# A change to a kernel

A Trainium2 kernel in Tile. Each change is traced through the code before it is run; then its result is given, and at the end why.

## The reference

~~~python
import jax, jax.numpy as jnp
from jax import lax
import numpy as np
D_MODEL = 1024
BATCH = 1
SEQ = 1024
DEPTH = 1
CHUNK = 64
N_META = 16
Q_BLOCK = 128
EPS = 1e-6
NEG_INF = -1e30
ROPE_BASE = 10000.0
FOX_HEADS = 8
FOX_HEAD_DIM = D_MODEL // (2 * FOX_HEADS)
FOX_WIDTH = FOX_HEADS * FOX_HEAD_DIM
MLA_HEADS = 8
MLA_NOPE_DIM = 64
MLA_ROPE_DIM = 32
MLA_V_DIM = D_MODEL // (2 * MLA_HEADS)
MLA_Q_RANK = D_MODEL // 4
MLA_KV_RANK = D_MODEL // 8
MLA_QK_DIM = MLA_NOPE_DIM + MLA_ROPE_DIM
MLA_WIDTH = MLA_HEADS * MLA_V_DIM
D_MIX = FOX_WIDTH + MLA_WIDTH
IN_SPLITS = (FOX_WIDTH, FOX_WIDTH, FOX_WIDTH, FOX_HEADS, FOX_WIDTH,
             MLA_Q_RANK, MLA_KV_RANK, MLA_ROPE_DIM, MLA_WIDTH)
D_IN = sum(IN_SPLITS)
kernel_name = "hybrid_fox_mla_parallel_heads"
def _rmsnorm(x, g):
    xf = x.astype(jnp.float32)
    r = lax.rsqrt(jnp.mean(xf * xf, axis=-1, keepdims=True) + EPS)
    return (xf * r * g.astype(jnp.float32)).astype(x.dtype)
def _rope(x, cos, sin):
    half = x.shape[-1] // 2
    x1, x2 = x[..., :half], x[..., half:]
    c, s = cos[None, :, None, :], sin[None, :, None, :]
    return jnp.concatenate([x1 * c - x2 * s, x1 * s + x2 * c], axis=-1)
def _chunk_id(p):
    return jnp.where(p < N_META, 0, 1 + (p - N_META) // CHUNK)
def _chunk_end(p):
    if p < N_META:
        return N_META
    return N_META + ((p - N_META) // CHUNK + 1) * CHUNK
def _block_sweep(q, k, v, scale, key_end, mask_and_bias):
    L = q.shape[1]
    outs = []
    for q0 in range(0, L, Q_BLOCK):
        kend = key_end(q0)
        s = jnp.einsum('bqhd,bkhd->bhqk', q[:, q0:q0 + Q_BLOCK], k[:, :kend]).astype(jnp.float32) * scale
        s = mask_and_bias(s, q0, kend)
        p = jax.nn.softmax(s, axis=-1).astype(v.dtype)
        outs.append(jnp.einsum('bhqk,bkhd->bqhd', p, v[:, :kend]))
    return jnp.concatenate(outs, axis=1)
def _layer(x, norm_pre, norm_post, w_in, b_f, q_norm, w_uq, kv_norm, w_ukv, w_out, cos, sin):
    B, L, _ = x.shape
    h = _rmsnorm(x, norm_pre)
    proj = h @ w_in
    (fq, fk, fv, f_logit, f_gate, c_q, c_kv, k_r, m_gate) = jnp.split(
        proj, np.cumsum(IN_SPLITS)[:-1].tolist(), axis=-1)
    fq = fq.reshape(B, L, FOX_HEADS, FOX_HEAD_DIM)
    fk = fk.reshape(B, L, FOX_HEADS, FOX_HEAD_DIM)
    fv = fv.reshape(B, L, FOX_HEADS, FOX_HEAD_DIM)
    log_f = jax.nn.log_sigmoid((f_logit + b_f).astype(jnp.float32))
    cum = jnp.cumsum(log_f, axis=1).transpose(0, 2, 1)
    def fox_mask_bias(s, q0, kend):
        qpos = q0 + jnp.arange(Q_BLOCK)
        kpos = jnp.arange(kend)
        decay = cum[:, :, q0:q0 + Q_BLOCK, None] - cum[:, :, None, :kend]
        return jnp.where(kpos[None, :] <= qpos[:, None], s + decay, NEG_INF)
    fox = _block_sweep(fq, fk, fv, FOX_HEAD_DIM ** -0.5,
                       lambda q0: q0 + Q_BLOCK, fox_mask_bias)
    fox = fox.reshape(B, L, FOX_WIDTH) * jax.nn.silu(f_gate)
    q = (_rmsnorm(c_q, q_norm) @ w_uq).reshape(B, L, MLA_HEADS, MLA_QK_DIM)
    q = jnp.concatenate([q[..., :MLA_NOPE_DIM], _rope(q[..., MLA_NOPE_DIM:], cos, sin)], axis=-1)
    kv = (_rmsnorm(c_kv, kv_norm) @ w_ukv).reshape(B, L, MLA_HEADS, MLA_NOPE_DIM + MLA_V_DIM)
    k_nope, mv = kv[..., :MLA_NOPE_DIM], kv[..., MLA_NOPE_DIM:]
    k_rope = _rope(k_r[:, :, None, :], cos, sin)
    k = jnp.concatenate([k_nope, jnp.broadcast_to(k_rope, (B, L, MLA_HEADS, MLA_ROPE_DIM))], axis=-1)
    def mla_mask(s, q0, kend):
        cq = _chunk_id(q0 + jnp.arange(Q_BLOCK))
        ck = _chunk_id(jnp.arange(kend))
        return jnp.where(ck[None, :] <= cq[:, None], s, NEG_INF)
    mla = _block_sweep(q, k, mv, MLA_QK_DIM ** -0.5,
                       lambda q0: min(L, _chunk_end(q0 + Q_BLOCK - 1)), mla_mask)
    mla = mla.reshape(B, L, MLA_WIDTH) * jax.nn.silu(m_gate)
    y = jnp.concatenate([fox, mla], axis=-1) @ w_out
    return x + _rmsnorm(y, norm_post)
def setup_inputs(seed: int = 0) -> dict:
    key = jax.random.key(seed)
    ks = jax.random.split(key, 14)
    n = jax.random.normal
    f32 = jnp.float32
    return {
        "x": n(ks[0], (BATCH, SEQ, D_MODEL), f32),
        "meta": n(ks[1], (N_META, D_MODEL), f32),
        "norm_pre": 1.0 + 0.05 * n(ks[2], (DEPTH, D_MODEL), f32),
        "norm_post": 1.0 + 0.05 * n(ks[3], (DEPTH, D_MODEL), f32),
        "w_in": n(ks[4], (DEPTH, D_MODEL, D_IN), f32) * D_MODEL ** -0.5,
        "b_f": 2.0 + 0.5 * n(ks[5], (DEPTH, FOX_HEADS), f32),
        "q_norm": 1.0 + 0.05 * n(ks[6], (DEPTH, MLA_Q_RANK), f32),
        "w_uq": n(ks[7], (DEPTH, MLA_Q_RANK, MLA_HEADS * MLA_QK_DIM), f32) * MLA_Q_RANK ** -0.5,
        "kv_norm": 1.0 + 0.05 * n(ks[8], (DEPTH, MLA_KV_RANK), f32),
        "w_ukv": n(ks[9], (DEPTH, MLA_KV_RANK, MLA_HEADS * (MLA_NOPE_DIM + MLA_V_DIM)), f32) * MLA_KV_RANK ** -0.5,
        "w_out": n(ks[10], (DEPTH, D_MIX, D_MODEL), f32) * D_MIX ** -0.5,
    }
def reference(x, meta, norm_pre, norm_post, w_in, b_f, q_norm, w_uq, kv_norm, w_ukv, w_out):
    B, S, D = x.shape
    L = S + N_META
    Lp = ((L + Q_BLOCK - 1) // Q_BLOCK) * Q_BLOCK
    h = jnp.concatenate([
        jnp.broadcast_to(meta.astype(x.dtype)[None], (B, N_META, D)),
        x,
        jnp.zeros((B, Lp - L, D), x.dtype)], axis=1)
    pos = jnp.arange(Lp, dtype=jnp.float32)
    inv_freq = ROPE_BASE ** (-jnp.arange(0, MLA_ROPE_DIM, 2, dtype=jnp.float32) / MLA_ROPE_DIM)
    ang = pos[:, None] * inv_freq[None, :]
    cos, sin = jnp.cos(ang).astype(x.dtype), jnp.sin(ang).astype(x.dtype)
    for l in range(DEPTH):
        h = _layer(h, norm_pre[l], norm_post[l], w_in[l], b_f[l], q_norm[l], w_uq[l],
                   kv_norm[l], w_ukv[l], w_out[l], cos, sin)
    return h[:, N_META:N_META + S]
_drawn_inputs = setup_inputs
def setup_inputs(seed=0):
    import zlib
    import numpy as np
    out = dict(_drawn_inputs(seed))
    spreads = {}
    factors = {'q_norm': 5.054, 'kv_norm': 3.14}
    for name, (base, spread) in spreads.items():
        noise = np.random.default_rng([zlib.crc32(name.encode()), seed]).standard_normal(out[name].shape)
        drawn = base * np.exp(spread * noise) if base else spread * noise
        out[name] = __import__('jax').numpy.asarray(drawn.astype(out[name].dtype))
    for name, factor in factors.items():
        out[name] = (out[name] * factor).astype(out[name].dtype)
    return out
~~~

## The kernel

This version passes the check below. Parts that the changes do not touch are left out, as marked.

~~~python
from collections import deque
from contextlib import ExitStack
import concourse.bass as bass
import concourse.tile as tile
from concourse import mybir
from concourse._compat import with_exitstack
from concourse.masks import make_identity
F32 = mybir.dt.float32
F32R = mybir.dt.float32r
BF16 = mybir.dt.bfloat16
F16 = mybir.dt.float16
AF = mybir.ActivationFunctionType
ALU = mybir.AluOpType
AX = mybir.AxisListType
PSUM = bass.MemoryType.PSUM
DRAM = bass.MemoryType.DRAM
P = 128
D = 1024
S = 1024
NM = 16
L = NM + S
NC = D // P
NT = S // P
H = 8
HD = 64
EPS = 1e-6
# ... lines 27 to 30 left out
COL_FQ, COL_FK, COL_FV, COL_F, COL_FG = 0, 512, 1024, 1536, 1544
COL_CQ, COL_CKV, COL_KR, COL_MG = 2056, 2312, 2440, 2472
@with_exitstack
def hybrid_kernel(ctx, tc, x, meta, norm_pre, norm_post, w_in, b_f, q_norm, w_uq, kv_norm, w_ukv, w_out,
                  rope_nat, rope_q, out):
    nc = tc.nc
    V, A, G, T, SY = nc.vector, nc.scalar, nc.gpsimd, nc.tensor, nc.sync
    def pool(name, bufs=1, space=None, side=None):
        kw = {}
        if space is not None:
            kw["space"] = space
        if side is not None:
            kw["side"] = side
        st = ExitStack()
        return st.enter_context(tc.tile_pool(name=name, bufs=bufs, **kw)), st
    dram, dram_st = pool("dram", space=DRAM)
    ctx.enter_context(dram_st)
    nat_d = dram.tile([NT + 1, P, 512], F32, name="nat_d")
    og_d = dram.tile([8, P, S], F32, name="og_d")
    mg_d = dram.tile([4, P, S], F32, name="mg_d")
    cum_d = dram.tile([2, H, L], F32, name="cum_d")
    y_d = dram.tile([NT, P, D], F32, name="y_d")
    const, const_st = pool("const")
    ctx.enter_context(const_st)
    ident = const.tile([P, P], F32, name="ident")
    make_identity(nc, ident)
    ident16 = const.tile([P, P], BF16, name="ident16")
    V.tensor_copy(ident16, ident)
    tri = const.tile([P, P], BF16, name="tri")
    G.memset(tri, 0.0)
    G.affine_select(tri, tri, pattern=[[-1, P]], compare_op=ALU.is_ge, fill=MASKED, base=0, channel_multiplier=1)
    blk = const.tile([P, 64], BF16, name="blk")
    G.memset(blk, 0.0)
    G.memset(blk[0:64, :], MASKED)
    zo = const.tile([P, 2], F32, name="zo")
    G.memset(zo, 0.0)
    G.memset(zo[64:65, 1:2], 1.0)
# ... lines 68 to 75 stand in the diff
    SY.dma_start(gkv, kv_norm[0].rearrange("(c p) -> p c", p=P), allow_slow_non_contiguous=True)
    bf = const.tile([H, 1], F32, name="bf")
# ... lines 78 to 153 stand in the diff
                c = 4 * g + k
# ... lines 155 to 200 stand in the diff
        V.tensor_scalar(zt[:, c0 : c0 + n * P], pf[0:H, k0 : k0 + n, :], bf, None, ALU.add)
    na = cu.tile([H, L], F32, name="na")
    V.scalar_tensor_tensor(na, zt, -1.0, zt, ALU.mult, ALU.min)
    ee = cu.tile([H, L], F32, name="ee")
    A.activation(ee, na, AF.Exp)
    uu = cu.tile([H, L], F32, name="uu")
    V.tensor_scalar(uu, ee, 1.0, None, ALU.add)
    lu = cu.tile([H, L], F32, name="lu")
    A.activation(lu, uu, AF.Ln)
    V.scalar_tensor_tensor(ee, uu, 1.0, ee, ALU.subtract, ALU.subtract)
    A.activation(uu, lu, AF.Exp, scale=-1.0)
    V.tensor_tensor(ee, ee, uu, ALU.mult)
    V.tensor_tensor(lu, lu, ee, ALU.subtract)
    V.scalar_tensor_tensor(lu, zt, 0.0, lu, ALU.min, ALU.subtract)
    V.memset(uu, 1.0)
    V.tensor_tensor_scan(na, uu, lu, 0.0, ALU.mult, ALU.add)
    chi = cu.tile([H, L], F32R, name="chi")
    clo = cu.tile([H, L], F32R, name="clo")
    A.mul(chi, na, -1.0)
# ... lines 220 to 241 stand in the diff
    ps_g, ps_g_st = pool("ps_g", bufs=2, space=PSUM)
# ... lines 243 to 249 stand in the diff
        G.memset(PH[k][:, 0:96], 0.0)
    ST = [[at.tile([P, L], F32R, name=f"st{b}{k}") for k in range(4)] for b in range(2)]
    bg = deque()
    bg_done = [0.0]
    bg_total = [0.0]
    def bg_add(cost, fn):
        bg.append((cost, fn))
        bg_total[0] += cost
    def bg_run(frac):
        while bg and bg_done[0] + 0.5 * bg[0][0] <= frac * bg_total[0]:
            c, fn = bg.popleft()
            fn()
            bg_done[0] += c
    def bg_flush():
        while bg:
# ... lines 265 to 272 stand in the diff
        unit_no[0] += 1
        s2 = ps_s.tile([P, 2, 512], F32, name="s2", tag="s2")
        pieces = []
        for b, (p0, p1, k0) in enumerate(((112, 512, 0), (512, 1024, 400))):
            p1 = min(p1, 112 + W)
            if p0 < p1:
                pieces.append((s2[:, b, p0 - 512 * b : p1 - 512 * b], k0, p1 - p0))
        if i == NT - 1:
            s3 = ps_g.tile([P, 512], F32, name="s3", tag="g")
            pieces.append((s3[:, 0:P], 912, P))
        for pi, (o, k0, w) in enumerate(pieces):
            last = pi == len(pieces) - 1
            for q, (sta, mov, rows) in enumerate(passes):
                T.matmul(o, sta[0:rows, i * P : (i + 1) * P], mov[0:rows, k0 : k0 + w],
                         start=q == 0, stop=q == len(passes) - 1 and not last)
            if last:
                T.matmul(o[:, w - mask_w : w], ident16, mask, start=False, stop=True)
        sf = s2.rearrange("p a b -> p (a b)")
        nb = at.tile([P, 2], F32, name="nb", tag="nb", bufs=4)
        pr = at.tile([P, L], F32, name="pr", tag="pr", bufs=2)
        if i < NT - 1:
            V.tensor_reduce(nb[:, 0:1], sf[:, 112 : 112 + W], AX.X, ALU.max, negate=True)
            A.activation(pr[:, 0:W], sf[:, 112 : 112 + W], AF.Exp, bias=nb[:, 0:1], accum_out=sums[:, i : i + 1])
        else:
            V.tensor_reduce(nb[:, 0:1], sf[:, 112:1024], AX.X, ALU.max, negate=True)
            V.tensor_reduce(nb[:, 1:2], s3[:, 0:P], AX.X, ALU.max, negate=True)
            V.tensor_tensor(nb[:, 0:1], nb[:, 0:1], nb[:, 1:2], ALU.min)
            A.activation(pr[:, 0:912], sf[:, 112:1024], AF.Exp, bias=nb[:, 0:1], accum_out=sums[:, i : i + 1])
            A.activation(pr[:, 912:L], s3[:, 0:P], AF.Exp, bias=nb[:, 0:1], accum_out=sums[:, NT : NT + 1])
        ph = PH[u % NPH]
        A.activation(ph[:, 112 : 112 + W], pr[:, 0:W], AF.Copy, scale=PSCALE)
# ... lines 304 to 318 stand in the diff
    def drain(keep):
        while len(pending) > keep:
            pending.popleft()()
    def head_end(onat, hh, sums):
        def fn():
            V.tensor_tensor(sums[:, NT - 1 : NT], sums[:, NT - 1 : NT], sums[:, NT : NT + 1], ALU.add)
            rs = at.tile([P, NT], F32, name="rs", tag="rs", bufs=2)
            V.reciprocal(rs, sums[:, 0:NT])
            V.tensor_scalar(rs, rs, 0.5 / PSCALE, None, ALU.mult)
            o = onat[:, :, hh * HD : (hh + 1) * HD]
            G.tensor_tensor(o, o, rs.unsqueeze(2).to_broadcast([P, NT, HD]), ALU.mult)
        return fn
    def pair_end(onat, gate, pr_i):
        def half(z):
            def fn():
                ps = ps_g.tile([P, 512], F32, name="pso", tag="g")
                for k in range(4):
                    T.transpose(ps[:, k * P : (k + 1) * P], onat[:, 4 * z + k, :], ident)
                og = at.tile([P, 512], F32, name="og", tag="og", bufs=2)
                V.tensor_tensor(og, ps, gate[:, z * 512 : (z + 1) * 512], ALU.mult)
                G.dma_start(og_d[pr_i][:, z * 512 : (z + 1) * 512], og)
            return fn
# ... lines 341 to 354 stand in the diff
        def fn():
            last()
            for e in ends:
                e()
# ... lines 359 to 373 stand in the diff
        for c in range(NC):
# ... lines 375 to 380 stand in the diff
        fill(K2, 64, 128, L, 0)
    def fox_proj(h):
        QS, KS, Q2, K2 = ST[h % 2]
        w = []
        def load():
            w.append(load_w(((COL_FQ + h * HD, HD), (COL_FK + h * HD, HD))))
            G.dma_start(K2[64:65, :], cum_d[0][h : h + 1, :])
            G.dma_start(K2[96:97, :], cum_d[1][h : h + 1, :])
        def group(c0, n):
            def fn():
                ps = ps_g.tile([P, 512], F32, name="psq", tag="g")
                chan_group(ps, w[0], c0, n)
                q0 = max(c0, NM)
                qs = slice(q0 - NM, c0 + n - NM)
                pq = ps[0:64, q0 - c0 : n]
                pk = ps[64:128, 0:n]
                ks = slice(c0, c0 + n)
                A.activation(QS[0:64, qs], pq, AF.Copy, scale=0.125)
                A.activation(Q2[0:64, qs], pq, AF.Copy, scale=0.125)
                A.copy(KS[0:64, ks], pk)
                A.copy(KS[64:128, ks], pk)
                V.scalar_tensor_tensor(QS[64:128, qs], pq, 0.125, QS[0:64, qs].bitcast(F32), ALU.mult, ALU.subtract)
                V.tensor_tensor(K2[0:64, ks], pk, KS[0:64, ks].bitcast(F32), ALU.subtract)
            return fn
        return [load], [(n / 1040.0 * 10.4, group(c0, n)) for c0, n in CHUNKS]
    def gate_proj(col, gate, dst=None):
        w = []
        def load():
            w.append(load_w(((col, P),)))
        def group(c0, n):
# ... lines 411 to 417 stand in the diff
                    G.dma_start(dst[:, c0 : c0 + n], gate[:, c0 : c0 + n])
            return fn
        return [load], [(5.2, group(c0, n)) for c0, n in HALVES]
    def start(job):
        for f in job[0]:
            f()
        return job[1]
    for _, g in start(fox_proj(0)):
        g()
    onat = gate = None
    for h in range(H):
        pr_i, hh = divmod(h, 2)
        jobs = []
        if hh == 0:
            onat = at.tile([P, NT, P], F32, name="onat", tag="onat", bufs=1)
            gate = at.tile([P, S], F32, name="gate", tag="gate", bufs=1)
        if h < H - 1:
            jobs.append(fox_proj(h + 1))
# ... lines 436 to 449 stand in the diff
    ctx.enter_context(mp_st)
    pp, pp_st = pool("pp", side="right")
    cqh = mp.tile([P, 2, S], F32R, name="cqh")
    cql = mp.tile([P, 2, S], F32R, name="cql")
    ckh = mp.tile([P, L], F32R, name="ckh")
    ckl = mp.tile([P, L], F32R, name="ckl")
    rq_t = mp.tile([P, S], F32, name="rq_t")
    SY.dma_start(rq_t, rope_q)
    KS3 = [(ST[0][2], ST[0][3]), (ST[1][2], ST[1][3]),
           (mp.tile([P, L], F32R, name="kh2"), mp.tile([P, L], F32R, name="kl2"))]
    for t in range(NT + 1):
        nt = pp.tile([P, 448], F32, name="nt", tag="ntm", bufs=2)
        G.dma_start(nt, nat_d[t][:, 0:448])
        ps = ps_g.tile([P, 512], F32, name="psn", tag="g")
        cols = (256, 320) if t == 0 else (0, 128, 256, 320)
        for k, c0 in enumerate(cols):
            T.transpose(ps[:, k * P : (k + 1) * P], nt[:, c0 : c0 + P], ident)
        if t > 0:
            cs = slice((t - 1) * P, t * P)
            pv = ps[:, 0:256].rearrange("p (c k) -> p c k", c=2)
            A.copy(cqh[:, :, cs], pv)
            V.tensor_tensor(cql[:, :, cs], pv, cqh[:, :, cs].bitcast(F32), ALU.subtract)
            kc = slice(NM + (t - 1) * P, NM + t * P)
            a, b, n = 256, 384, P
        else:
            kc = slice(0, NM)
            a, b, n = 112, 240, NM
        A.copy(ckh[:, kc], ps[:, a : a + n])
        V.tensor_tensor(ckl[:, kc], ps[:, a : a + n], ckh[:, kc].bitcast(F32), ALU.subtract)
        for kh, kl in KS3:
            A.copy(kh[64:128, kc], ps[64:128, b : b + n])
            V.tensor_tensor(kl[64:128, kc], ps[64:128, b : b + n], kh[64:128, kc].bitcast(F32), ALU.subtract)
    wkr = pp.tile([P, 2, H, HD], F32, name="wkr")
    wkh = mp.tile([P, 2, H, HD], F32R, name="wkh")
    wkl = mp.tile([P, 2, H, HD], F32R, name="wkl")
    wkv = w_ukv[0].rearrange("p (h k d) -> p k h d", k=2, d=HD)
# ... lines 486 to 492 stand in the diff
    ckm_l = pp.tile([P, P], F32R, name="ckm_l")
    for m, src in ((ckm_h, ckh), (ckm_l, ckl)):
        fill(m, 0, P, 96, 0)
        V.tensor_copy(m[:, 96:112], src[:, 0:NM].bitcast(F32))
        V.tensor_copy(m[:, 112:128], src[:, 0:NM].bitcast(F32))
    for t in range(NT + 1):
        ps = ps_g.tile([P, 512], F32, name="psv", tag="g")
        if t == 0:
            sh, sl = ckm_h, ckm_l
        else:
            sh, sl = ckh[:, NM + (t - 1) * P : NM + t * P], ckl[:, NM + (t - 1) * P : NM + t * P]
# ... lines 504 to 511 stand in the diff
    wqv = w_uq[0].rearrange("(c p) (h e) -> p c h e", p=P, e=96)
    def mla_q(h):
# ... lines 514 to 527 stand in the diff
                hi, lo = w[0]
                ps = ps_g.tile([P, 512], F32, name="psq", tag="g")
                for c in range(2):
                    T.matmul(ps, hi[:, c, :], cqh[:, c, c0 : c0 + n], start=c == 0, stop=False)
                    T.matmul(ps, hi[:, c, :], cql[:, c, c0 : c0 + n], start=False, stop=False)
                    T.matmul(ps, lo[:, c, :], cqh[:, c, c0 : c0 + n], start=False, stop=c == 1)
                qt = mp.tile([P, 512], F32, name="qt", tag="qt", bufs=1)
                V.tensor_tensor(qt, ps, rq_t[:, c0 : c0 + n], ALU.mult)
                A.copy(QH[:, c0 : c0 + n], qt)
                G.tensor_tensor(QL[:, c0 : c0 + n], qt, QH[:, c0 : c0 + n].bitcast(F32), ALU.subtract)
            return fn
        return [load], [(1.3, group(c0, n)) for c0, n in HALVES]
    def mla_k(pair):
        def group(c0, n):
            def fn():
                ps = ps_g.tile([P, 512], F32, name="psk", tag="g")
                hi, lo = wkhf[:, 0, pair * P : (pair + 1) * P], wklf[:, 0, pair * P : (pair + 1) * P]
                T.matmul(ps[:, 0:n], hi, ckh[:, c0 : c0 + n], start=True, stop=False)
                T.matmul(ps[:, 0:n], hi, ckl[:, c0 : c0 + n], start=False, stop=False)
                T.matmul(ps[:, 0:n], lo, ckh[:, c0 : c0 + n], start=False, stop=True)
                for b in range(2):
                    src = ps[64 * b : 64 * b + 64, 0:n]
                    kh, kl = KS3[(2 * pair + b) % 3]
                    A.copy(kh[0:64, c0 : c0 + n], src)
                    V.tensor_tensor(kl[0:64, c0 : c0 + n], src, kh[0:64, c0 : c0 + n].bitcast(F32), ALU.subtract)
            return fn
        return [(0.45, group(c0, n)) for c0, n in CHUNKS]
    wo_v = w_out[0].rearrange("(c p) n -> p c n", p=P)
    def load_wo(c, n0, n1):
        raw = mo.tile([P, 512], F32, name="wor", tag="wor", bufs=1)
        hi = mo.tile([P, 512], F32R, name="woh", tag="woh", bufs=8)
        G.dma_start(raw, wo_v[:, c, n0:n1])
        A.copy(hi, raw)
        lo = mo.tile([P, 512], F32R, name="wol", tag="wol", bufs=8)
        G.tensor_tensor(lo, raw, hi.bitcast(F32), ALU.subtract)
        return hi, lo
    def load_og(t, c0):
        raw = mo.tile([P, 4, P], F32, name="ogr", tag="ogr", bufs=1)
        hi = mo.tile([P, 4, P], F32R, name="ogh", tag="ogh", bufs=2)
        for c in range(4):
            G.dma_start(raw[:, c, :], og_d[c0 + c][:, t * P : (t + 1) * P])
        A.copy(hi, raw)
        lo = mo.tile([P, 4, P], F32R, name="ogl", tag="ogl", bufs=2)
        G.tensor_tensor(lo, raw, hi.bitcast(F32), ALU.subtract)
        return hi, lo
    def out_group(ps, og, wos):
        hi, lo = og
        for c in range(4):
            wh, wl = wos[c]
            T.matmul(ps, hi[:, c, :], wh, start=c == 0, stop=False)
            T.matmul(ps, hi[:, c, :], wl, start=False, stop=False)
            T.matmul(ps, lo[:, c, :], wh, start=False, stop=c == 3)
    wo_cur = {}
    def fox_out(t):
        og = []
        def load():
            og.append(load_og(t, 0))
        def group(z):
            def fn():
# ... lines 587 to 590 left out
                ys = mp.tile([P, 512], F32, name="ys", tag="ys", bufs=1)
                V.tensor_copy(ys, ps)
                G.dma_start(y_d[t][:, z * 512 : (z + 1) * 512], ys)
# ... lines 594 to 597 left out
    for h in range(H):
        p4, hh = divmod(h, 2)
        if hh == 0:
            onat = at.tile([P, NT, P], F32, name="onatm", tag="onat", bufs=1)
            gate = at.tile([P, S], F32, name="gatem", tag="gate", bufs=1)
            G.dma_start(gate, mg_d[p4])
        if h < H - 1:
            for cost, g in start(mla_q(h + 1)):
                bg_add(cost, g)
        ld, gs = fox_out(h)
        ld()
        for cost, g in gs:
            bg_add(cost, g)
        if hh == 1 and h < H - 1:
            for cost, g in mla_k(p4 + 1):
                bg_add(cost, g)
        QH, QL = ST[h % 2][0:2]
        KH, KL = KS3[h % 3]
        run_head(h, hh, ((QH, KH, P), (QL, KH, P), (QH, KL, P)), blk, 64, onat,
                 pair_end(onat, gate, 4 + p4) if hh else [])
    drain(0)
    at_st.close()
    fin, fin_st = pool("fin", side="left")
    ctx.enter_context(fin_st)
    gpost = fin.tile([P, D], F32, name="gpost")
    SY.dma_start(gpost, norm_post[0:1, :].to_broadcast([P, D]))
    wos = [[load_wo(4 + c, z * 512, z * 512 + 512) for c in range(4)] for z in range(2)]
    for t in range(NT):
        og = load_og(t, 4)
        y1 = fin.tile([P, D], F32, name="y1", tag="y1", bufs=2)
        G.dma_start(y1, y_d[t])
        xr = fin.tile([P, D], F32, name="xr", tag="xr", bufs=2)
        G.dma_start(xr, x[0, t * P : (t + 1) * P, :])
        for z in range(2):
            ps = ps_g.tile([P, 512], F32, name="psy", tag="g")
            out_group(ps, og, wos[z])
# ... lines 634 to 646 stand in the diff
_INS = ['x', 'meta', 'norm_pre', 'norm_post', 'w_in', 'b_f', 'q_norm', 'w_uq', 'kv_norm', 'w_ukv', 'w_out']
def _rope_tables():
    import numpy as np
    pos = np.arange(L, dtype=np.float32)
    inv = (10000.0 ** (-np.arange(0, 32, 2, dtype=np.float64) / 32.0)).astype(np.float32)
    ang = (pos[:, None] * inv[None, :]).astype(np.float64)
    c, s = np.cos(ang).astype(np.float32), np.sin(ang).astype(np.float32)
    nat = np.concatenate([c, c, -s, s], axis=1)
    first = np.zeros((P, 64), np.float32)
    first[96:112] = nat[:NM]
    first[112:128] = nat[:NM]
    nat = np.concatenate([first[None], nat[NM:].reshape(NT, P, 64)], axis=0)
    ct, st = c[NM:].T, s[NM:].T
    q = np.concatenate([np.ones((64, S), np.float32), ct, ct, -st, st], axis=0)
    return np.ascontiguousarray(nat), np.ascontiguousarray(q)
def kernel(**inputs):
    import numpy as _np
    import concourse.bacc as _bacc
    from concourse.bass_utils import run_bass_kernel_spmd as _run
    nc = _bacc.Bacc("TRN2", target_bir_lowering=False, num_devices=1)
    arrays, args = {}, []
    nat, q = _rope_tables()
    for name, a in [(n, inputs[n]) for n in _INS] + [("rope_nat", nat), ("rope_q", q)]:
        a = _np.ascontiguousarray(a)
        arrays[f"in_{name}"] = a
        args.append(nc.dram_tensor(f"in_{name}", a.shape, mybir.dt.from_np(a.dtype), kind="ExternalInput").ap())
    o = nc.dram_tensor("out_0", (1, S, D), F32, kind="ExternalOutput").ap()
    with tile.TileContext(nc) as tc:
        hybrid_kernel(tc, *args, o)
    r = _run(nc, [arrays], core_ids=[0])
    return r.results[0]["out_0"]
~~~

## The check

Each version is built for the chip and then run in the instruction-level simulator with its race detector on. The run must end, and the outputs must be finite and agree with the reference within bounds. A version can fail by a data race, a semaphore race, a deadlock, NaN or inf, wrong values, a read of memory that it has not written, or a refusal by the build. The simulator fills memory that was never written with NaN and refuses most reads of bytes that still belong to an earlier tile. Tile gives a tile its slot at its first write; tiles of one tag take their slots in the order in which the code first writes them, while other ready work may be reordered; a deadlock over slots is found when the kernel is built.

## Change 1, to the kernel above

~~~diff
--- before.py
+++ after.py
@@ -68,8 +68,8 @@
     G.memset(zo[96:97, 1:2], 1.0)
     def fill(t, p0, p1, n, k):
         V.tensor_copy(t[p0:p1, 0:n], zo[p0:p1, k : k + 1].to_broadcast([p1 - p0, n]))
-    gpre = const.tile([P, NC], F32, name="gpre")
-    SY.dma_start(gpre, norm_pre[0].rearrange("(c p) -> p c", p=P), allow_slow_non_contiguous=True)
+    eps_t = const.tile([P, 1], F32, name="eps_t")
+    G.memset(eps_t, EPS)
     gq = const.tile([P, 2], F32, name="gq")
     SY.dma_start(gq, q_norm[0].rearrange("(c p) -> p c", p=P), allow_slow_non_contiguous=True)
     gkv = const.tile([P, 1], F32, name="gkv")
@@ -78,76 +78,82 @@
     SY.dma_start(bf, b_f[0].rearrange("(h o) -> h o", o=1), allow_slow_non_contiguous=True)
     V_pool, V_st = pool("vp", side="left")
     ctx.enter_context(V_st)
-    Vt = V_pool.tile([P, NT + 1, H, 3, HD], BF16, name="Vt")
+    Vt = V_pool.tile([P, NT + 1, H + 1, 3, HD], BF16, name="Vt")
     xt_pool, xt_st = pool("xt", side="right")
     xTh = xt_pool.tile([P, NC, L], F32R, name="xTh")
     xTl = xt_pool.tile([P, NC, L], F32R, name="xTl")
     fw, fw_st = pool("fw", bufs=2, side="right")
+    def split(raw, hi, lo, hi_eng, lo_eng):
+        if hi_eng is A:
+            A.copy(hi, raw)
+        else:
+            hi_eng.tensor_copy(hi, raw)
+        lo_eng.tensor_tensor(lo, raw, hi.bitcast(F32), ALU.subtract)
+    def rsqrt_mean(pl, ss, n, tag):
+        lg = pl.tile([P, n], F32, name="lg", tag=f"lg{tag}", bufs=2)
+        A.activation(lg, ss, AF.Ln, bias=eps_t)
+        r0 = pl.tile([P, n], F32, name="r0", tag=f"r0{tag}", bufs=2)
+        A.activation(r0, lg, AF.Exp, scale=-0.5)
+        v = pl.tile([P, n], F32, name="v", tag=f"v{tag}", bufs=2)
+        V.tensor_scalar(v, ss, EPS, -0.5, ALU.add, ALU.mult)
+        V.tensor_tensor(v, v, r0, ALU.mult)
+        V.tensor_tensor(v, v, r0, ALU.mult)
+        r = pl.tile([P, n], F32, name="r", tag=f"r{tag}", bufs=2)
+        V.scalar_tensor_tensor(r, v, 1.5, r0, ALU.add, ALU.mult)
+        return r
     a2, a2_st = pool("a2", side="left")
-    wraw, wraw_st = pool("wraw", bufs=4, side="left")
+    a1, a1_st = pool("a1", side="left")
     xa, xa_st = pool("xa", side="right")
     xs, xs_st = pool("xs", bufs=2, side="right")
-    a1, a1_st = pool("a1", side="right")
     ps_a, ps_a_st = pool("ps_a", bufs=4, space=PSUM)
-    ps_t, ps_t_st = pool("ps_t", bufs=4, space=PSUM)
+    ps_t, ps_t_st = pool("ps_t", bufs=2, space=PSUM)
     xTmh = xa.tile([P, NC, P], F32R, name="xTmh")
     xTml = xa.tile([P, NC, P], F32R, name="xTml")
     rnat = xa.tile([P, NT + 1, 64], F32, name="rnat")
-    SY.dma_start(rnat, rope_nat.rearrange("t p c -> p t c"))
     fnat = xa.tile([P, NT + 1, H], F32, name="fnat")
-    xts = []
-    for t in range(NT + 1):
-        xt = xs.tile([P, D], F32, name=f"xt{t}", tag="xt")
-        if t == 0:
-            G.memset(xt, 0.0)
-            SY.dma_start(xt[96:112, :], meta)
-            SY.dma_start(xt[112:128, :], meta)
-        else:
-            SY.dma_start(xt, x[0, (t - 1) * P : t * P, :])
-        xts.append(xt)
     W1 = 424
     w1h = a1.tile([P, NC, W1], F32R, name="w1h")
     w1l = a1.tile([P, NC, W1], F32R, name="w1l")
     w2h = a2.tile([P, NC, 512], F32R, name="w2h")
     w2l = a2.tile([P, NC, 512], F32R, name="w2l")
     wv = w_in[0].rearrange("(c p) n -> p c n", p=P)
-    def split(raw, hi, lo, scale):
-        A.activation(hi, raw, AF.Copy, scale=scale)
-        V.scalar_tensor_tensor(lo, raw, scale, hi.bitcast(F32), ALU.mult, ALU.subtract)
-    for c in range(NC):
-        raw = wraw.tile([P, 512], F32, name="wraw1", tag="wraw")
-        A.dma_start(raw[:, 0:416], wv[:, c, COL_CQ : COL_CQ + 416])
-        A.dma_start(raw[:, 416:424], wv[:, c, COL_F : COL_F + 8])
-        split(raw[:, 0:W1], w1h[:, c, :], w1l[:, c, :], gpre[:, c : c + 1])
-    for c in range(NC):
-        raw = wraw.tile([P, 512], F32, name="wraw2", tag="wraw")
-        A.dma_start(raw, wv[:, c, COL_FV : COL_FV + 512])
-        split(raw, w2h[:, c, :], w2l[:, c, :], gpre[:, c : c + 1])
+    gB = xa.tile([P, D], F32, name="gB")
+    xts = []
+    def load_x(t):
+        xt = xs.tile([P, D], F32, name=f"xt{t}", tag="xt")
+        if t == 0:
+            G.memset(xt[0:96, :], 0.0)
+            SY.dma_start(xt[96:112, :], meta)
+            SY.dma_start(xt[112:128, :], meta)
+        else:
+            SY.dma_start(xt, x[0, (t - 1) * P : t * P, :])
+        xts.append(xt)
+    def load_w1(c0, c1):
+        raw = fw.tile([P, 2, 512], F32, name="wraw1", tag="wr", bufs=2)
+        SY.dma_start(raw[:, 0 : c1 - c0, 0:416], wv[:, c0:c1, COL_CQ : COL_CQ + 416])
+        SY.dma_start(raw[:, 0 : c1 - c0, 416:424], wv[:, c0:c1, COL_F : COL_F + 8], allow_slow_non_contiguous=True)
+        split(raw[:, 0 : c1 - c0, 0:W1], w1h[:, c0:c1, :], w1l[:, c0:c1, :], A, V)
+    def load_w2(c0, c1):
+        raw = fw.tile([P, 2, 512], F32, name="wraw2", tag="wr", bufs=2)
+        SY.dma_start(raw[:, 0 : c1 - c0, :], wv[:, c0:c1, COL_FV : COL_FV + 512])
+        split(raw[:, 0 : c1 - c0, :], w2h[:, c0:c1, :], w2l[:, c0:c1, :], V, G)
     def xh(t, c):
         return xTmh[:, c, :] if t == 0 else xTh[:, c, NM + (t - 1) * P : NM + t * P]
     def xl(t, c):
         return xTml[:, c, :] if t == 0 else xTl[:, c, NM + (t - 1) * P : NM + t * P]
-    def rms_scale(src, n, tagp, scale=None):
-        junk = xs.tile([P, D], BF16, name="junk", tag="junk", bufs=1)
-        ss = xs.tile([P, 1], F32, name="ss", tag=f"ss{tagp}", bufs=2)
-        A.activation(junk[:, :n], src, AF.Square, accum_out=ss)
-        v = xs.tile([P, 1], F32, name="v", tag=f"v{tagp}", bufs=2)
-        V.tensor_scalar(v, ss, 1.0 / n, EPS, ALU.mult, ALU.add)
-        sd = xs.tile([P, 1], F32, name="sd", tag=f"sd{tagp}", bufs=2)
-        A.activation(sd, v, AF.Sqrt)
-        r = xs.tile([P, 1], F32, name="r", tag=f"r{tagp}", bufs=2)
-        V.reciprocal(r, sd)
-        return r
     def natural_group(ps, t, wh, wl, lo, n):
         o = ps[:, lo : lo + n]
         for c in range(NC):
             T.matmul(o, xh(t, c), wh[:, c, lo : lo + n], start=c == 0, stop=False)
             T.matmul(o, xh(t, c), wl[:, c, lo : lo + n], start=False, stop=False)
             T.matmul(o, xl(t, c), wh[:, c, lo : lo + n], start=False, stop=c == NC - 1)
-    for t in range(NT + 1):
+    def normed_xT(t):
         xt = xts[t]
-        r = rms_scale(xt, D, "x")
-        V.tensor_scalar(xt, xt, r, None, ALU.mult)
+        junk = ps_t.tile([P, D], F32, name="junk", tag="junk", bufs=1)
+        ss = xs.tile([P, 1], F32, name="ss", tag="ssx", bufs=2)
+        A.activation(junk, xt, AF.Square, scale=D**-0.5, accum_out=ss)
+        r = rsqrt_mean(xs, ss, 1, "x")
+        V.scalar_tensor_tensor(xt, xt, r, gB, ALU.mult, ALU.mult)
         for g in range(2):
             pt = ps_t.tile([P, 4, P], F32, name="pt", tag="pt")
             for k in range(4):
@@ -155,46 +161,85 @@
                 T.transpose(pt[:, k, :], xt[:, c * P : (c + 1) * P], ident)
             sl = slice(4 * g, 4 * g + 4)
             if t == 0:
-                A.copy(xTmh[:, sl, :], pt)
-                V.tensor_tensor(xTml[:, sl, :], pt, xTmh[:, sl, :].bitcast(F32), ALU.subtract)
-                A.copy(xTh[:, sl, 0:NM], pt[:, :, 112:128])
-                V.tensor_tensor(xTl[:, sl, 0:NM], pt[:, :, 112:128], xTh[:, sl, 0:NM].bitcast(F32), ALU.subtract)
+                split(pt, xTmh[:, sl, :], xTml[:, sl, :], A, V)
+                split(pt[:, :, 112:128], xTh[:, sl, 0:NM], xTl[:, sl, 0:NM], A, V)
             else:
                 cs = slice(NM + (t - 1) * P, NM + t * P)
-                A.copy(xTh[:, sl, cs], pt)
-                V.tensor_tensor(xTl[:, sl, cs], pt, xTh[:, sl, cs].bitcast(F32), ALU.subtract)
+                split(pt, xTh[:, sl, cs], xTl[:, sl, cs], A, V)
+    def latents(t):
         ps = ps_a.tile([P, 512], F32, name="ps1", tag="psa")
         lo = 256 if t == 0 else 0
         natural_group(ps, t, w1h, w1l, lo, W1 - lo)
-        nt = xs.tile([P, 512], F32, name="nt", tag="nt", bufs=1)
+        nt = xs.tile([P, 448], F32, name="nt", tag="nt", bufs=1)
+        junk = ps_t.tile([P, D], F32, name="junk2", tag="junk", bufs=1)
+        ss = xs.tile([P, 2], F32, name="ss2", tag="ss2", bufs=2)
         if t > 0:
-            rq = rms_scale(ps[:, 0:256], 256, "q")
-            V.tensor_scalar(nt[:, 0:256], ps[:, 0:256], rq, 96.0**-0.5, ALU.mult, ALU.mult)
+            A.activation(junk[:, 0:256], ps[:, 0:256], AF.Square, scale=1.0 / 16.0, accum_out=ss[:, 0:1])
         else:
-            V.memset(nt[:, 0:256], 0.0)
-        rkv = rms_scale(ps[:, 256:384], P, "k")
-        V.tensor_scalar(nt[:, 256:384], ps[:, 256:384], rkv, None, ALU.mult)
+            V.memset(ss[:, 0:1], 1.0)
+        A.activation(junk[:, 0:128], ps[:, 256:384], AF.Square, scale=P**-0.5, accum_out=ss[:, 1:2])
+        r = rsqrt_mean(xs, ss, 2, "l")
+        if t > 0:
+            V.tensor_scalar(nt[:, 0:256], ps[:, 0:256], r[:, 0:1], 96.0**-0.5, ALU.mult, ALU.mult)
+        V.tensor_scalar(nt[:, 256:384], ps[:, 256:384], r[:, 1:2], None, ALU.mult)
+        kr = xs.tile([P, 40], F32, name="kr", tag="kr", bufs=2)
+        V.tensor_copy(kr, ps[:, 384:424])
         t1 = xs.tile([P, 32], F32, name="t1", tag="t1", bufs=2)
-        V.tensor_tensor(t1, ps[:, 384:416], rnat[:, t, 0:32], ALU.mult)
+        G.tensor_tensor(t1, kr[:, 0:32], rnat[:, t, 0:32], ALU.mult)
         t2 = xs.tile([P, 32], F32, name="t2", tag="t2", bufs=2)
-        V.tensor_tensor(t2[:, 0:16], ps[:, 400:416], rnat[:, t, 32:48], ALU.mult)
-        V.tensor_tensor(t2[:, 16:32], ps[:, 384:400], rnat[:, t, 48:64], ALU.mult)
-        V.tensor_tensor(nt[:, 384:416], t1, t2, ALU.add)
-        V.tensor_copy(nt[:, 416:448], nt[:, 384:416])
-        A.copy(fnat[:, t, :], ps[:, 416:424])
-        SY.dma_start(nat_d[t][:, 0:448], nt[:, 0:448])
+        G.tensor_tensor(t2[:, 0:16], kr[:, 16:32], rnat[:, t, 32:48], ALU.mult)
+        G.tensor_tensor(t2[:, 16:32], kr[:, 0:16], rnat[:, t, 48:64], ALU.mult)
+        G.tensor_tensor(nt[:, 384:416], t1, t2, ALU.add)
+        G.tensor_tensor(nt[:, 416:448], t1, t2, ALU.add)
+        G.tensor_copy(fnat[:, t, :], kr[:, 32:40])
+        c0 = 256 if t == 0 else 0
+        SY.dma_start(nat_d[t][:, c0:448], nt[:, c0:448])
+    def split3(pl, ps, t, s0, bufs=1):
+        src = ps[:, 0:512].rearrange("p (h d) -> p h d", h=H)
+        v = [Vt[:, t, s0 : s0 + H, k, :] for k in range(3)]
+        rr = pl.tile([P, H, HD], F32, name="rr", tag="rr", bufs=bufs)
+        A.copy(v[0], src)
+        V.tensor_tensor(rr, src, v[0], ALU.subtract)
+        A.copy(v[1], rr)
+        G.tensor_tensor(v[2], rr, v[1], ALU.subtract)
+    def values(t):
+        ps = ps_a.tile([P, 512], F32, name="ps2", tag="psa")
+        natural_group(ps, t, w2h, w2l, 0, 512)
+        split3(xa, ps, t, 1)
+    load_x(0)
+    SY.dma_start(gB, norm_pre[0:1, :].to_broadcast([P, D]))
+    load_x(1)
+    normed_xT(0)
+    for c in range(0, NC, 2):
+        load_w1(c, c + 2)
+    SY.dma_start(rnat, rope_nat.rearrange("t p c -> p t c"))
+    normed_xT(1)
+    load_x(2)
+    for c in range(0, NC, 2):
+        load_w2(c, c + 2)
+    LAG = 3
+    for t in range(NT + 1 + LAG):
+        if t <= NT:
+            latents(t)
+            if t + 2 <= NT:
+                normed_xT(t + 2)
+            if t + 3 <= NT:
+                load_x(t + 3)
+        if t >= LAG:
+            values(t - LAG)
+        if t == NT:
+            break
+    xs_st.close()
     a1_st.close()
-    xs_st.close()
-    cu, cu_st = pool("cu", side="right")
+    cu, cu_st = pool("cu", side="left")
     zt = cu.tile([H, L], F32, name="zt")
     for g in range(3):
         pf = ps_t.tile([P, 4, P], F32, name="pf", tag="pt")
         tt = [t for t in range(4 * g, 4 * g + 4) if t <= NT]
         for k, t in enumerate(tt):
             T.transpose(pf[0:H, k, :], fnat[:, t, :], ident)
-        for k, t in enumerate(tt):
-            if t == 0:
-                V.tensor_scalar(zt[:, 0:NM], pf[0:H, k, 112:128], bf, None, ALU.add)
+        if g == 0:
+            V.tensor_scalar(zt[:, 0:NM], pf[0:H, 0, 112:128], bf, None, ALU.add)
         k0 = 1 if g == 0 else 0
         n = len(tt) - k0
         c0 = NM + (tt[k0] - 1) * P
@@ -220,22 +265,12 @@
     V.scalar_tensor_tensor(clo, na, -1.0, chi.bitcast(F32), ALU.mult, ALU.subtract)
     for k, src in enumerate((chi, clo)):
         SY.dma_start(cum_d[k], src.bitcast(F32))
-    def split3(ps, t, rr):
-        src = ps[:, 0:512].rearrange("p (h d) -> p h d", h=H)
-        A.copy(Vt[:, t, :, 0, :], src)
-        V.tensor_tensor(rr, src, Vt[:, t, :, 0, :], ALU.subtract)
-        A.copy(Vt[:, t, :, 1, :], rr)
-        G.tensor_tensor(Vt[:, t, :, 2, :], rr, Vt[:, t, :, 1, :], ALU.subtract)
-    for t in range(NT + 1):
-        ps = ps_a.tile([P, 512], F32, name="ps2", tag="psa")
-        natural_group(ps, t, w2h, w2l, 0, 512)
-        rr = xa.tile([P, H, HD], F32, name="rr", tag="rr", bufs=1)
-        split3(ps, t, rr)
+    for t in range(NT + 1 - LAG, NT + 1):
+        values(t)
     ps_t_st.close()
     ps_a_st.close()
     cu_st.close()
     xa_st.close()
-    wraw_st.close()
     a2_st.close()
     at, at_st = pool("at", side="left")
     ps_s, ps_s_st = pool("ps_s", bufs=2, space=PSUM)
@@ -243,7 +278,7 @@
     ps_o, ps_o_st = pool("ps_o", bufs=2, space=PSUM)
     for st in (ps_s_st, ps_g_st, ps_o_st):
         ctx.enter_context(st)
-    NPH = 2
+    NPH = 3
     PHW = P + 2 * S
     PH = [at.tile([P, PHW], F16, name=f"PH{k}") for k in range(NPH)]
     for k in range(NPH):
@@ -265,8 +300,9 @@
             bg.popleft()[1]()
         bg_done[0] = bg_total[0] = 0.0
     unit_no = [0]
+    LAGU = 2
     pending = deque()
-    def attention_unit(h, i, passes, mask, mask_w, onat, hh, sums):
+    def attention_unit(vh, i, passes, mask, mask_w, onat, hh, sums):
         n = i + 1
         W = NM + P * n
         u = unit_no[0]
@@ -304,15 +340,15 @@
         V.scalar_tensor_tensor(ph[:, P + P * n : P + 2 * P * n], pr[:, NM:W], PSCALE, ph[:, P : P + P * n],
                                ALU.mult, ALU.subtract)
         V.scalar_tensor_tensor(ph[:, 96:112], pr[:, 0:NM], PSCALE, ph[:, 112:128], ALU.mult, ALU.subtract)
-        pT = at.tile([P, 2 * NT + 1, P], F16, name="pT", tag="pT", bufs=2)
+        pT = at.tile([P, 2 * NT + 1, P], F16, name="pT", tag="pT", bufs=3)
         SY.dma_start_transpose(pT[:, 0 : 2 * n + 1, :], ph[:, 0 : P + 2 * P * n])
         def finish():
             av = ps_o.tile([P, 3, HD], F32, name="av", tag="av")
             avf = av.rearrange("p t d -> p (t d)")
             for j in range(n + 1):
-                T.matmul(avf, pT[:, j, :], Vt[:, j, h].rearrange("p t d -> p (t d)"), start=j == 0, stop=False)
+                T.matmul(avf, pT[:, j, :], Vt[:, j, vh].rearrange("p t d -> p (t d)"), start=j == 0, stop=False)
             for j in range(1, n + 1):
-                T.matmul(avf[:, 0:128], pT[:, n + j, :], Vt[:, j, h, 0:2].rearrange("p t d -> p (t d)"),
+                T.matmul(avf[:, 0:128], pT[:, n + j, :], Vt[:, j, vh, 0:2].rearrange("p t d -> p (t d)"),
                          start=False, stop=j == n)
             V.tensor_reduce(onat[:, i, hh * HD : (hh + 1) * HD], av.rearrange("p t d -> p d t"), AX.X, ALU.add)
         pending.append(finish)
@@ -341,14 +377,14 @@
         return [half(0), half(1)]
     UW = [NM + P * (i + 1) for i in range(NT)]
     UT = float(sum(UW))
-    def run_head(h, hh, passes, mask, mask_w, onat, after):
+    def run_head(vh, hh, passes, mask, mask_w, onat, after):
         sums = at.tile([P, NT + 1], F32, name="sums", tag="sums", bufs=2)
         acc = 0.0
         for i in range(NT):
-            attention_unit(h, i, passes, mask, mask_w, onat, hh, sums)
+            attention_unit(vh, i, passes, mask, mask_w, onat, hh, sums)
             acc += UW[i]
             bg_run(acc / UT)
-            drain(1)
+            drain(LAGU)
         bg_flush()
         ends = [head_end(onat, hh, sums)] + after
         last = pending.pop()
@@ -359,15 +395,14 @@
         pending.append(fn)
     wvw = w_in[0].rearrange("(c p) n -> p c n", p=P)
     def load_w(segs):
-        raw = fw.tile([P, NC, P], F32, name="wr", tag="wr", bufs=1)
+        raw = fw.tile([P, NC, P], F32, name="wr", tag="wr", bufs=2)
         o = 0
         for c0, n in segs:
-            G.dma_start(raw[:, :, o : o + n], wvw[:, :, c0 : c0 + n], allow_slow_non_contiguous=True)
+            SY.dma_start(raw[:, :, o : o + n], wvw[:, :, c0 : c0 + n], allow_slow_non_contiguous=True)
             o += n
         hi = fw.tile([P, NC, P], F32R, name="wh", tag="wh")
         lo = fw.tile([P, NC, P], F32R, name="wl", tag="wl")
-        for c in range(NC):
-            split(raw[:, c, :], hi[:, c, :], lo[:, c, :], gpre[:, c : c + 1])
+        split(raw, hi, lo, A, G)
         return hi, lo
     def chan_group(ps, w, c0, n):
         hi, lo = w
@@ -375,6 +410,7 @@
             T.matmul(ps[:, 0:n], hi[:, c, :], xTh[:, c, c0 : c0 + n], start=c == 0, stop=False)
             T.matmul(ps[:, 0:n], hi[:, c, :], xTl[:, c, c0 : c0 + n], start=False, stop=False)
             T.matmul(ps[:, 0:n], lo[:, c, :], xTh[:, c, c0 : c0 + n], start=False, stop=c == NC - 1)
+    fg, fg_st = pool("fg", side="right")
     for b in range(2):
         QS, KS, Q2, K2 = ST[b]
         fill(Q2, 64, 128, L, 1)
@@ -411,7 +447,7 @@
             def fn():
                 ps = ps_g.tile([P, 512], F32, name="psg", tag="g")
                 chan_group(ps, w[0], NM + c0, n)
-                e = at.tile([P, 512], F32, name="ge", tag="ge", bufs=1)
+                e = fg.tile([P, 512], F32, name="ge", tag="ge", bufs=1)
                 A.activation(e, ps, AF.Tanh, scale=0.5)
                 V.scalar_tensor_tensor(gate[:, c0 : c0 + n], e, 1.0, ps, ALU.add, ALU.mult)
                 if dst is not None:
@@ -436,14 +472,15 @@
         if hh == 0:
             jobs.append(gate_proj(COL_FG + pr_i * P, gate))
         else:
-            mgt = at.tile([P, S], F32, name="mgt", tag="mgt", bufs=1)
+            mgt = fg.tile([P, S], F32, name="mgt", tag="mgt", bufs=1)
             jobs.append(gate_proj(COL_MG + pr_i * P, mgt, mg_d[pr_i]))
         for j in jobs:
             for cost, g in start(j):
                 bg_add(cost, g)
         QS, KS, Q2, K2 = ST[h % 2]
-        run_head(h, hh, ((QS, KS, P), (Q2, K2, P)), tri, P, onat, pair_end(onat, gate, pr_i) if hh else [])
+        run_head(h + 1, hh, ((QS, KS, P), (Q2, K2, P)), tri, P, onat, pair_end(onat, gate, pr_i) if hh else [])
     drain(0)
+    fg_st.close()
     fw_st.close()
     xt_st.close()
     mp, mp_st = pool("mp", side="right")
@@ -486,7 +523,8 @@
     for k in range(2):
         G.dma_start(wkr[:, k], wkv[:, k], allow_slow_non_contiguous=True)
     for k in range(2):
-        split(wkr[:, k], wkh[:, k], wkl[:, k], gkv)
+        V.tensor_scalar(wkr[:, k], wkr[:, k], gkv, None, ALU.mult)
+        split(wkr[:, k], wkh[:, k], wkl[:, k], A, V)
     wkhf = wkh.rearrange("p k h d -> p k (h d)")
     wklf = wkl.rearrange("p k h d -> p k (h d)")
     ckm_h = pp.tile([P, P], F32R, name="ckm_h")
@@ -504,8 +542,7 @@
         T.matmul(ps, sh, wkhf[:, 1], start=True, stop=False)
         T.matmul(ps, sh, wklf[:, 1], start=False, stop=False)
         T.matmul(ps, sl, wkhf[:, 1], start=False, stop=True)
-        rr = pp.tile([P, H, HD], F32, name="rrm", tag="rrm", bufs=2)
-        split3(ps, t, rr)
+        split3(pp, ps, t, 0)
     pp_st.close()
     mo, mo_st = pool("mo", side="right")
     ctx.enter_context(mo_st)
@@ -514,14 +551,15 @@
         QH, QL = ST[h % 2][0:2]
         w = []
         def load():
-            raw = mp.tile([P, 2, P], F32, name="wqr", tag="wqr", bufs=2)
+            raw = mp.tile([P, 2, P], F32, name="wqr", tag="wqr", bufs=1)
             hi = mp.tile([P, 2, P], F32R, name="wqh", tag="wqh", bufs=2)
             G.dma_start(raw[:, :, 0:96], wqv[:, :, h, :], allow_slow_non_contiguous=True)
             G.dma_start(raw[:, :, 96:112], wqv[:, :, h, 80:96], allow_slow_non_contiguous=True)
             G.dma_start(raw[:, :, 112:128], wqv[:, :, h, 64:80], allow_slow_non_contiguous=True)
             lo = mp.tile([P, 2, P], F32R, name="wql", tag="wql", bufs=2)
             for c in range(2):
-                split(raw[:, c, :], hi[:, c, :], lo[:, c, :], gq[:, c : c + 1])
+                G.tensor_scalar(raw[:, c, :], raw[:, c, :], gq[:, c : c + 1], None, ALU.mult)
+            split(raw, hi, lo, A, G)
             w.append((hi, lo))
         def group(c0, n):
             def fn():
@@ -634,13 +672,8 @@
             V.tensor_tensor(y1[:, z * 512 : (z + 1) * 512], ps, y1[:, z * 512 : (z + 1) * 512], ALU.add)
         junk = fin.tile([P, D], BF16, name="junkm", tag="junkm")
         ss = fin.tile([P, 1], F32, name="ssm", tag="ssm", bufs=2)
-        A.activation(junk, y1, AF.Square, accum_out=ss)
-        v = fin.tile([P, 1], F32, name="vm", tag="vm", bufs=2)
-        V.tensor_scalar(v, ss, 1.0 / D, EPS, ALU.mult, ALU.add)
-        sd = fin.tile([P, 1], F32, name="sdm", tag="sdm", bufs=2)
-        A.activation(sd, v, AF.Sqrt)
-        r = fin.tile([P, 1], F32, name="rm", tag="rm", bufs=2)
-        V.reciprocal(r, sd)
+        A.activation(junk, y1, AF.Square, scale=D**-0.5, accum_out=ss)
+        r = rsqrt_mean(fin, ss, 1, "y")
         V.scalar_tensor_tensor(y1, y1, r, gpost, ALU.mult, ALU.mult)
         V.tensor_tensor(y1, y1, xr, ALU.add)
         SY.dma_start(out[0, t * P : (t + 1) * P, :], y1)
~~~

### Trace

1. Hunks in order.
- `gpre` gives way to `eps_t` [128,1]. `Vt` gains a head slot, H+1.
- `split` loses its scale and takes engines. `rsqrt_mean` is new, using Ln, Exp and one Newton step.
- Pool `wraw` goes, `a1` moves left, `ps_t` drops to bufs=2 and gains tag `junk` [128,1024] F32.
- New `gB`, `load_x`, `load_w1`, `load_w2` (tag `wr` of `fw`), `normed_xT`.
- `latents`: `nt` is [128,448], the rope moves to GpSimd through `kr`, the `V.memset(nt[:, 0:256], 0.0)` goes, the store becomes `nat_d[t][:, c0:448]`.
- `split3` takes a slot offset, `values(t)` is interleaved with LAG=3, `cu` moves left.
- `NPH` 3, `pT` bufs 3, `LAGU` 2, head index `vh`.
- `load_w`: `wr` bufs 2, queue SY, whole-tile split. New pool `fg` for `ge` and `mgt`.
- `wkr` and `wqr` are scaled in place before `split`. `wqr` bufs 1. The final norm uses `rsqrt_mean`.

2. PSUM in the first phase. `ps_a` holds 4 banks of `psa`. `pt` is 4×128×4 = 2048 B, 2 banks. `junk` is 4096 B, 2 banks. The total is 8 of 8, which fits. The Square writes an fp32 output from ScalarE, a 4-byte dtype as PSUM writes require. In `latents` the source is a `psa` bank and the output is the `junk` tile, a different live tile.

3. GpSimd operands. The Trainium skill, "PSUM — Partial Sum Buffer", states that GpSimd cannot touch PSUM at all. Does any moved op see PSUM? `V.tensor_copy(kr, ps[:, 384:424])` evacuates first, and the G ops read `kr`, `rnat`, `t1`, `t2`. `split(pt, ..., A, V)` keeps PSUM on A and V, with one PSUM input each. `load_w2`, `load_w` and `mla_q` use G only on SBUF tiles. The index map is right: `kr[:, 16:32]` is `ps[:, 400:416]`, `kr[:, 32:40]` is `ps[:, 416:424]`, the forget logits.

4. Gains. `gpre` scaled weight rows. Now `V.scalar_tensor_tensor(xt, xt, r, gB, mult, mult)` scales x columns once, and neither `load_w1`, `load_w2` nor `load_w` scales again. `gB` is loaded before `normed_xT(0)`. Square with scale D^-0.5 sums to the mean. With m = ss+EPS, v = -0.5·m·r0², r = (v+1.5)·r0, the Newton step for rsqrt. Scales 1/16 for 256 columns and P^-0.5 for 128 give means too. At t=0, `ss[:, 0:1]` is set to 1.0, so Ln reads two written columns. The arithmetic matches the reference.

5. `xt` of tile 0. `G.memset(xt[0:96, :], 0.0)` plus two DMAs to 96:112 and 112:128 cover all 128 partitions. Zero rows give Ln(1e-6), finite.

6. Loop order, tag `xt` with 2 slots. Before the loop: load 0, load 1, norm 0, norm 1, load 2. Load 2 needs the slot of tile 0, freed by the transposes of `normed_xT(0)`. Trip 0: latents(0), norm 2, load 3. Trip 5: latents(5), norm 7, load 8, values(2). Trip 6: norm 8, values(3). Trip 8: latents(8), values(5), break. The tail `range(6, 9)` runs values 6, 7, 8. Every tile 0..8 is normed before its latents and gets values once. `a2` and `xa` stay open through the tail. Each `junk`, `nt`, `rr` release depends only on earlier work, so no slot cycle forms here.

7. Pool closing. Left: vp, a2, a1; a1 closes, cu opens and closes, a2 closes. Right: xt, fw, xa, xs; xs, xa close, fg opens, then fg, fw, xt close. The order is last-in first-out on both sides.

8. SBUF in the fox phase, per partition. const about 1.2 KB, `Vt` 9×9×3×64×2 = 31104, xT 66560, fw 8192×3 = 24576, fg 6144. at: PH 13056, ST 33280, pr 8320, pT 13056, onat 4096, gate 4096, og 4096, small tags about 200. The sum is about 209,800 against roughly 212,992 usable, a margin near 3 KB. The MLA phase cannot be summed fully: lines 587 to 590 and 594 to 597 are left out. It gains 3456 + 4352 + 4352 and sheds `ge`, `mgt`, 1024 of `wqr` and one `rrm` slot, 9216 in all. A refusal there stays possible but is not shown.

9. `Vt` slots. Fox writes 1..8 and reads `h + 1`. MLA writes 0..7 through `split3(pp, ps, t, 0)` and reads `h`. `drain(0)` precedes the MLA writes in program order, so the tracked dependencies hold.

10. Attention pipeline. With `drain(2)`, unit i writes `pT` while finishes i-2 and i-1 are pending: three live tiles, three slots. At a head end the pending list is [f6, fn]; f6 drains after unit 0 of the next head and fn after unit 1. The next pair's `onat` is first written in f0, drained after unit 2, later than fn. The fox `gate` group costs 5.2 of a total 20.8 and sits behind 10.4 of `fox_proj`, so it runs at frac ≥ 0.625, after unit 1 (416/4736). Head 6 still has `fox_proj(7)`. In MLA, `G.dma_start(gate, mg_d[p4])` is traced before fn, but it is a new tile waiting on release of the old one, and ready work may pass it.

11. `nat_d`. The writer is now `c0 = 256 if t == 0 else 0` with `SY.dma_start(nat_d[t][:, c0:448], nt[:, c0:448])`. For t=1..8 columns 0:448 are stored. For t=0 only 256:448. The removed memset and the full-width store were what filled `nat_d[0][:, 0:256]`. Does another line write those bytes? The printed code has no other writer of `nat_d`, and the left-out ranges (27 to 30, 587 to 590, 594 to 597) lie before the tile exists or after the reader. The reader is unchanged: `G.dma_start(nt, nat_d[t][:, 0:448])` for t in 0..8. On its first trip it reads 128×256 fp32 values that nothing wrote.

12. What follows from that read. At t=0 `cols = (256, 320)`, so the transposes take `nt[:, 256:384]` and `nt[:, 320:448]`. The unwritten columns never enter a matmul or an output, so the final values stay unaffected. The access itself still happens on every schedule: the DMA reads never-written DRAM and would carry the NaN fill into `nt`.

13. Weighing. The read of `nat_d[0][:, 0:256]` is certain and is the first fault in the run. The check lists a read of unwritten memory as a failure. It may instead be reported as NaN on the way, and if the simulator only copies the fill, the version could pass, since the columns are unused. A space refusal in the MLA phase would come earlier but is only possible. The forecast is a failure at that load, as a read of memory never written.

Verdict before the run: it reads memory that it has not written, or goes out of bounds (chance of passing: 27 in 100).

### Result

The version produced NaN or inf.

~~~text
NonfiniteError: nat_d_57 has 32768 nan elements, 57.14285714285714%
~~~

## Why change 1 failed

Another version passed the same check. Against the failing version:

~~~diff
--- before.py
+++ after.py
@@ -496,7 +496,8 @@
            (mp.tile([P, L], F32R, name="kh2"), mp.tile([P, L], F32R, name="kl2"))]
     for t in range(NT + 1):
         nt = pp.tile([P, 448], F32, name="nt", tag="ntm", bufs=2)
-        G.dma_start(nt, nat_d[t][:, 0:448])
+        n0 = 256 if t == 0 else 0
+        G.dma_start(nt[:, n0:448], nat_d[t][:, n0:448])
         ps = ps_g.tile([P, 512], F32, name="psn", tag="g")
         cols = (256, 320) if t == 0 else (0, 128, 256, 320)
         for k, c0 in enumerate(cols):
~~~

The message names `nat_d` with 32768 NaN elements, 57.14%. The load `G.dma_start(nt, nat_d[t][:, 0:448])` covers 128 × 448 = 57344 elements, and 32768 / 57344 = 57.14%, where 32768 = 128 × 256. That is `nat_d[0][:, 0:256]`.

The change sets `c0 = 256 if t == 0 else 0` and stores only `nat_d[t][:, c0:448]`, so for tile 0 those columns are never written and keep the simulator's NaN fill. The first trip of the MLA loop reads them. The same load stands in the passing kernel, protected by `V.memset(nt[:, 0:256], 0.0)` and the store of `nt[:, 0:448]`.

The deciding rule comes from the message: NaN in the source range of a DMA stops the run, whether or not the values are used later.

The repair adds `n0 = 256 if t == 0 else 0` and loads `nt[:, n0:448]` from `nat_d[t][:, n0:448]`, matching the stored range. It removes the read itself, and at t=0 `cols = (256, 320)` transposes only columns 256:384 and 320:448, all loaded.

By the code, only the checker objects: on a chip the stale bytes would land in columns of `nt` that no instruction consumes (not run).

The trace in hindsight. Step 11 decided it: it matched the narrowed store against the unchanged load and counted 128×256 unwritten values, the 32768 of the message. Step 13 ranked the report as "a read of memory never written" first; the simulator reported the NaN fill at that load, its named alternative.

The result settles two doubts: the simulator does not copy the fill silently, and the MLA-phase space, left unsummed in step 8 because lines were left out, fits, since the kernel built and ran. Step 11 also leaned on the position of left-out ranges to exclude another writer, which the NaN count confirms. No second fault was named.

To carry over. When a change narrows a store to a DRAM scratch tile or drops the memset that filled it, compare the written range with every later load of that tile, trip by trip, including the special first trip. In this simulator a load over unwritten DRAM columns was reported as NaN even though the columns were unused.
